# A change to a kernel

A Trainium2 kernel in raw Bass. Each change is traced through the code before it is run; then its result is given, and at the end why.

## The inputs

From the reference program:

~~~python
D_MODEL = 1024
BATCH = 1
SEQ = 1024
DEPTH = 1
DEC_BATCH = 8
DEC_SEQ = 8
PAST_LEN = 2048
PAGE_SIZE = 128
ATTN_HEADS = 8
HEAD_DIM = 64
ATTN_WIDTH = ATTN_HEADS * HEAD_DIM
N_KV_HEADS = 2
KV_GROUP = ATTN_HEADS // N_KV_HEADS
IDX_HEADS = 8
IDX_DIM = 64
INDEX_TOPK = 256
ROPE_THETA = 500000.0
Q_BLOCK = 128
CONV_CH = D_MODEL - ATTN_WIDTH
CONV_WIDTH = 31
D_FF = 4 * D_MODEL
RMS_EPS = 1e-6
LN_EPS = 1e-5
IN_SIZES = (ATTN_WIDTH, N_KV_HEADS * HEAD_DIM, N_KV_HEADS * HEAD_DIM,
            IDX_HEADS * IDX_DIM, IDX_DIM, IDX_HEADS, CONV_CH, CONV_CH)
D_IN = sum(IN_SIZES)
kernel_name = 'hymba_conformer_dsa_decoder_step'
_drawn_inputs = setup_inputs
def setup_inputs(seed: int = 0) -> dict:
    key = jax.random.key(seed)
    ks = jax.random.split(key, 24)
    n_pages = PAST_LEN // PAGE_SIZE
    n_used = DEC_BATCH * n_pages
    n_pool = n_used + n_used // 4
    nrm = jax.random.normal
    f32 = jnp.float32
    page_table = jax.random.permutation(ks[0], n_pool)[:n_used].reshape(DEC_BATCH, n_pages).astype(jnp.int32)
    return {
        'x_prompt': nrm(ks[1], (BATCH, SEQ, D_MODEL), f32),
        'x_sample': nrm(ks[2], (DEC_BATCH, DEC_SEQ, D_MODEL), f32),
        'cache_k': nrm(ks[3], (DEPTH, n_pool, PAGE_SIZE, N_KV_HEADS, HEAD_DIM), f32),
        'cache_v': nrm(ks[4], (DEPTH, n_pool, PAGE_SIZE, N_KV_HEADS, HEAD_DIM), f32),
        'cache_idx_k': nrm(ks[5], (DEPTH, n_pool, PAGE_SIZE, IDX_DIM), f32),
        'state_conv': 0.5 * nrm(ks[6], (DEPTH, DEC_BATCH, CONV_WIDTH - 1, CONV_CH), f32),
        'page_table': page_table,
        'norm_mix_pre': 1.0 + 0.05 * nrm(ks[7], (DEPTH, D_MODEL), f32),
        'w_in': nrm(ks[8], (DEPTH, D_MODEL, D_IN), f32) * D_MODEL ** -0.5,
        'conv_dw_w': nrm(ks[9], (DEPTH, CONV_WIDTH, CONV_CH), f32) * CONV_WIDTH ** -0.5,
        'conv_dw_b': 0.02 * nrm(ks[10], (DEPTH, CONV_CH), f32),
        'conv_ln_g': 1.0 + 0.05 * nrm(ks[11], (DEPTH, CONV_CH), f32),
        'conv_ln_b': 0.02 * nrm(ks[12], (DEPTH, CONV_CH), f32),
        'w_out': nrm(ks[13], (DEPTH, ATTN_WIDTH + CONV_CH, D_MODEL), f32) * (ATTN_WIDTH + CONV_CH) ** -0.5,
        'norm_mix_post': 1.0 + 0.05 * nrm(ks[14], (DEPTH, D_MODEL), f32),
        'norm_mlp_pre': 1.0 + 0.05 * nrm(ks[15], (DEPTH, D_MODEL), f32),
        'w_up': nrm(ks[16], (DEPTH, D_MODEL, D_FF), f32) * D_MODEL ** -0.5,
        'w_down': nrm(ks[17], (DEPTH, D_FF, D_MODEL), f32) * D_FF ** -0.5,
        'norm_mlp_post': 1.0 + 0.05 * nrm(ks[18], (DEPTH, D_MODEL), f32),
    }
def setup_inputs(seed=0):
    import zlib
    import numpy as np
    out = dict(_drawn_inputs(seed))
    spreads = {}
    factors = {'conv_ln_b': 3.777}
    for name, (base, spread) in spreads.items():
        noise = np.random.default_rng([zlib.crc32(name.encode()), seed]).standard_normal(out[name].shape)
        drawn = base * np.exp(spread * noise) if base else spread * noise
        out[name] = __import__('jax').numpy.asarray(drawn.astype(out[name].dtype))
    for name, factor in factors.items():
        out[name] = (out[name] * factor).astype(out[name].dtype)
    return out
~~~

## The kernel

This version passes the check below. Parts that the changes do not touch are left out, as marked.

~~~python
from contextlib import ExitStack
import numpy as np
import concourse.bass as bass
from concourse import mybir
F32 = mybir.dt.float32
BF16 = mybir.dt.bfloat16
U32 = mybir.dt.uint32
I32 = mybir.dt.int32
ALU = mybir.AluOpType
ACT = mybir.ActivationFunctionType
AX_X = mybir.AxisListType.X
P = 128
D = 1024
KC = D // P
SEQ = 1024
NB = 8
NT = 8
T = SEQ + NB * NT
RT = SEQ // P + 1
PAST = 2048
# ... lines 21 to 24 left out
HD = 64
NH = 8
NKV = 2
GRP = NH // NKV
# ... lines 29 to 40 left out
SCALE = HD ** -0.5
# ... lines 42 to 124 left out
def phase_project(nc, st, sem, sb_in, ps, bank, m, a, out):
    identf, hT, wslot, gvec, neghalf = m["identf"], m["hT"], m["w"], m["gvec"], m["neghalf"]
# ... lines 127 to 168 left out
    s_z = sem("p_z")
# ... lines 170 to 183 left out
    s_s = sem("p_s")
# ... lines 185 to 215 left out
    with nc.Block() as block:
        @block.sync
        def _(sp):
# ... lines 219 to 221 left out
            sp.dma_start(identf[:], a["identf"]).then_inc(s_first, 16)
# ... lines 223 to 244 left out
        def _(pool):
# ... lines 246 to 279 left out
            def rotate(u):
# ... lines 281 to 293 left out
                nc.gpsimd.tensor_tensor(x1, t[0], t[1], ALU.subtract).then_inc(s_ro, 1)
# ... lines 295 to 309 left out
        def _(act):
# ... lines 311 to 317 left out
            def normalise(i):
                n = rows_of(i)
                act.wait_ge(s_rs, i + 1)
                nc.scalar.activation(x[0:n, i % XB, :], x[0:n, i % XB, :], ACT.Copy,
                                     scale=rstd[0:n, i:i + 1]).then_inc(s_xn, 1)
            def take_z(u):
                g, i = units[u]
                n = rows_of(i)
                act.wait_ge(s_z, u + 1)
# ... lines 327 to 334 left out
                nc.scalar.copy(z[0:n, u % 2, 0:GRP_COLS[g]], src[0:n, 0:GRP_COLS[g]]).then_inc(s_ze, 1)
            def take_pages(e):
                act.wait_ge(s_kt, e + 1)
                pr, q = e // (NPG // 4), e % (NPG // 4)
                nc.scalar.copy(kiS[pr][:, q * 512:(q + 1) * 512], bank[2 + e % 2]).then_inc(s_ke, 1)
# ... lines 340 to 347 left out
            for k, (i, h) in enumerate(steps):
# ... lines 349 to 351 left out
                act.wait_ge(s_s, k + 1)
# ... lines 353 to 355 left out
            for q, (c, s, n, pr) in enumerate(ssteps):
                k = len(steps) + q
                act.wait_ge(s_s, k + 1)
# ... lines 359 to 364 left out
        def _(pe):
# ... lines 366 to 380 left out
            def project(u):
# ... lines 382 to 390 left out
                last.then_inc(s_z, 1)
# ... lines 392 to 419 left out
            for k, (i, h) in enumerate(steps):
# ... lines 421 to 428 left out
                last.then_inc(s_s, 1)
# ... lines 430 to 441 left out
            for q, (c, s, n, pr) in enumerate(ssteps):
# ... lines 443 to 445 left out
                nc.tensor.matmul(bank[4 + q % 4][:, 0:n], bqi[:, pr, :, :, :].rearrange("p a h t -> p (a h t)"),
                                 keys, start=True, stop=True).then_inc(s_s, 1)
# ... lines 448 to 451 left out
        def _(dve):
# ... lines 453 to 462 left out
            def take_t(u):
# ... lines 464 to 468 left out
                if g == 0 and i == RT - 1:
                    dve.wait_ge(s_zero, 1)
                    for h2 in range(2):
                        for b2 in range(2):
                            rows = src[h2 * HD:(h2 + 1) * HD, :, :].rearrange("p c (r b t) -> p r c b t", b=2, t=NT)
# ... lines 474 to 484 left out
                elif g == 1:
                    nc.vector.tensor_copy(kiH[0:HD, cols], src[0:HD, 0, :])
                    nc.vector.tensor_copy(kiH[HD:P, cols], src[0:HD, 0, :])
                    if i == RT - 1:
                        rows = src[0:HD, 0, :].rearrange("p (r b t) -> p r b t", b=2, t=NT)
                        for b2 in range(2):
                            nc.vector.tensor_copy(kiN[b2 * HD:(b2 + 1) * HD, :, :], rows[:, :, b2, :])
# ... lines 492 to 495 left out
                    last = nc.vector.tensor_tensor(kiL[0:HD, cols], src[0:HD, 0, :], kiH[0:HD, cols], ALU.subtract)
# ... lines 497 to 537 left out
def phase_select(nc, st, sem, sb_in, ps, bank, m, a, out):
    identf, hT, wslot, gvec = m["identf"], m["hT"], m["w"], m["gvec"]
# ... lines 540 to 605 left out
    s_t = sem("s_t")
# ... lines 607 to 611 left out
    s_z = sem("s_z")
# ... lines 613 to 625 left out
    def tie_sources(j):
        n, sc, mk = sets[j]
        if j < NSET - 1:
            return [(slice(0, sc.shape[1]), sc)]
        return [(slice(0, PAST), sc[:, 0:PAST].rearrange("n (r p) -> n p r", r=RUN)), (slice(PAST, KEYS), sc[:, PAST:])]
    def tie_targets(j):
        n, sc, mk = sets[j]
        if j < NSET - 1:
            return [(slice(0, sc.shape[1]), mk)]
        return [(slice(0, PAST), mk[:, 0:PAST].rearrange("n (r p) -> n r p", r=RUN)), (slice(PAST, KEYS), mk[:, PAST:])]
# ... lines 636 to 650 left out
    with nc.Block() as block:
        @block.sync
        def _(sp):
# ... lines 654 to 673 left out
            for h in range(2):
                cs2 = slice(2 * h, 2 * h + 2)
# ... lines 676 to 701 left out
        def _(pool):
# ... lines 703 to 707 left out
            for q, (n, c) in enumerate(uunits):
                t0, w = TCH[n]
                pool.wait_ge(s_g, q + 1)
                wp = min(w, SEQ - t0)
# ... lines 712 to 731 left out
            def rotate(i):
# ... lines 733 to 746 left out
                nc.gpsimd.tensor_tensor(x1, t[0], t[1], ALU.subtract).then_inc(s_ro, 1)
# ... lines 748 to 760 left out
            pool.wait_ge(s_z, RT)
            for kv in range(NKV):
                nc.gpsimd.memset(kL[(1 - kv) * HD:(2 - kv) * HD, kv, :].bitcast(F32), 0.0)
        @block.scalar
        def _(act):
            def take_history(e):
# ... lines 767 to 771 left out
                nc.scalar.copy(dst[:, :, :, 0, 2:PH], src[:, :, :, 0:PH - 2])
                for c in range(CC):
                    last = nc.scalar.copy(dst[:, c, :, 1:XS - 1, :],
                                          src[:, c, :, PH - 2:HIST].rearrange("p b (x s) -> p b x s", s=PH))
                last.then_inc(s_te, 1)
            def take_turn(i):
                n = rows_of(i)
                act.wait_ge(s_tq, i + 1)
                nc.scalar.activation(m["qT"][:, :, i * P:i * P + n],
                                     bank[i % 2].rearrange("p (c t) -> p c t", c=4)[:, :, 0:n], ACT.Copy,
                                     scale=SCALE).then_inc(s_tqe, 1)
            def take_q(i):
                n = rows_of(i)
                act.wait_ge(s_z, i + 1)
                if i >= 3:
                    act.wait_ge(s_tq, i - 2)
                nc.scalar.copy(z[0:n, i % 3, :], bank[2 + EVENTS.index(("q", i)) % 6][0:n, 0:QC]).then_inc(s_ze, 1)
            def take_u(q):
                n, c = uunits[q]
                t0, w = TCH[n]
                wp = min(w, SEQ - t0)
                b0 = 2 + 2 * (q % 3)
# ... lines 794 to 796 left out
                nc.scalar.activation(gate[:, q % 2, 0:w], bank[b0 + 1][:, 0:w], ACT.Sigmoid)
                nc.scalar.copy(ua[:, q % 2, 0:w], bank[b0][:, 0:w]).then_inc(s_g, 1)
            def take_conv(k):
# ... lines 800 to 802 left out
                nc.scalar.copy(up[:, g0:g0 + ng, 0:SEQ // PH], src[:, :, 0:SEQ // PH])
                late = src[:, :, SEQ // PH:].rearrange("p g (b x) -> p g b x", x=XS)[:, :, :, XS - 1]
                nc.scalar.copy(up[:, g0:g0 + ng, SEQ // PH:XO], late).then_inc(s_ce, 1)
# ... lines 806 to 820 left out
            nc.scalar.copy(tail[0:HIST, 0, :], bank[0][0:HIST, :]).then_inc(s_te, 1)
            act.wait_ge(s_tr, HEV + 2)
            nc.scalar.copy(tail[0:SROWS, 1, :], bank[1][0:SROWS, :]).then_inc(s_te, 1)
# ... lines 824 to 827 left out
            def scale_masks():
                act.wait_ge(s_cnt, COUNTS)
                for j in TIE_ORDER:
                    mk = sets[j][2]
                    nc.scalar.activation(mk, mk, ACT.Copy, scale=BIG, bias=-BIG).then_inc(s_ms, 1)
# ... lines 833 to 842 left out
            act.wait_ge(s_z, RT)
            for kv in range(NKV):
                for half in (kv, 1 - kv):
                    nc.scalar.copy(kH[half * HD:(half + 1) * HD, kv, :], kT[kv * HD:(kv + 1) * HD, 0:SEQ]).then_inc(s_kh, 1)
        @block.tensor
        def _(pe):
            def turn_history():
                pe.wait_ge(s_h, 16)
                for e in range(HEV):
                    r = NB // HEV * HIST
                    for c in range(CC):
                        last = nc.tensor.transpose(bank[e][:, c * P:c * P + r], hist[0:r, e, c * P:(c + 1) * P],
                                                   identf[0:r, 0:r])
                    last.then_inc(s_tr, 1)
            def turn_q(i):
# ... lines 858 to 861 left out
                for c in range(GRP):
                    last = nc.tensor.transpose(bank[i % 2][:, c * P:c * P + n], z[0:n, i % 3, c * P:(c + 1) * P],
                                               identf[0:n, 0:n])
# ... lines 865 to 878 left out
            def turn_new_rows():
                pe.wait_ge(s_um, len(uunits))
                pe.wait_ge(s_te, HEV)
                for c in range(CC):
                    last = nc.tensor.transpose(bank[0][0:HIST, c * P:(c + 1) * P], ulast[:, c, :], identf[:])
                last.then_inc(s_tr, 1)
                for c in range(CC):
                    last = nc.tensor.transpose(bank[1][0:SROWS, c * P:(c + 1) * P], unew[:, c, :], identf[:])
# ... lines 887 to 893 left out
            def project_q(e, i):
# ... lines 895 to 899 left out
                last.then_inc(s_z, 1)
# ... lines 901 to 923 left out
        def _(dve):
            dve.wait_ge(s_c, 16 * CONSTS)
            for i in range(SEQ // P):
# ... lines 927 to 935 left out
            nc.vector.tensor_reduce(eye[:], identf[:].rearrange("p (s c) -> p c s", c=CG), AX_X, ALU.add).then_inc(s_eye, 1)
# ... lines 937 to 992 left out
            nc.vector.tensor_scalar(need[:], count[:], -1.0, float(TOPK), ALU.mult, ALU.add).then_inc(s_t, 1)
            dve.wait_ge(s_t, 1)
            dve.wait_ge(s_u, len(uunits))
            dve.wait_ge(s_iw, 16 * 4)
            for q, j in enumerate(TIE_ORDER):
# ... lines 998 to 1004 left out
                last.then_inc(s_t, 1)
                dve.wait_ge(s_t, 3 * q + 2)
                nc.vector.tensor_tensor_scan(order[0:n, 0:w], tie[q % 2][0:n, 0:w], tie[q % 2][0:n, 0:w], 0.0, ALU.add,
                                             ALU.max).then_inc(s_t, 1)
                dve.wait_ge(s_t, 3 * q + 3)
                nc.vector.scalar_tensor_tensor(out=tie[q % 2][0:n, 0:w], in0=order[0:n, 0:w], scalar=need[0:n, j:j + 1],
                                               in1=tie[q % 2][0:n, 0:w], op0=ALU.is_le, op1=ALU.mult).then_inc(s_t, 1)
                dve.wait_ge(s_t, 3 * q + 4)
# ... lines 1013 to 1017 left out
            for kv in range(NKV):
                rows = slice(kv * HD, (kv + 1) * HD)
                dve.wait_ge(s_kh, 2 * kv + 1)
                nc.vector.tensor_tensor(kL[rows, kv, :], kT[rows, 0:SEQ], kH[rows, kv, :], ALU.subtract)
def phase_attend(nc, st, sem, sb_in, ps, bank, m, a, out):
    gvec, neghalf = m["gvec"], m["neghalf"]
    conv = m["moT"][:, CC:KC, :]
    identf, moT, mask, maskS = m["identf"], m["moT"], m["mask"], m["maskS"]
    kH, kL, s_ow, s_co = m["kH"], m["kL"], m["s_ow"], m["s_co"]
    qT, kT, v, repb = m["qT"], m["kT"], m["v"], m["repb"]
    NPAIR = NB // 2
    NBLK = SEQ // P
# ... lines 1030 to 1037 left out
    kpT = sb_in(st, "kpT", [P, 2, PAST])
    vnew = sb_in(st, "vnew", [NT, NB, P])
    bq = sb_in(st, "bq", [P, NB, NKV, GRP, NT])
    probS = sb_in(st, "probS", [P, KEYS])
    late = sb_in(st, "late", [P, 2 * NKV * SEQ])
    sm = sb_in(st, "sm", [P, 3, NPAIR])
    aoS = sb_in(st, "aoS", [P, 2, P])
    ones = sb_in(st, "ones", [P, P])
    lnv = sb_in(st, "lnv", [P, 2, RT])
    rwide = sb_in(st, "rwide", [P, GRP * P])
    with ExitStack() as prompt:
        qS = sb_in(prompt, "qS", [P, 2, NKV, GRP, P], F32R)
    with ExitStack() as sample:
# ... lines 1051 to 1057 stand in the diff
    gate = late[:, NST:NST + CC * 384].rearrange("p (c t) -> p c t", c=CC)
    spread = late[:, NST + CC * 384:NST + CC * 384 + 3 * P].rearrange("p (q t) -> p q t", t=P)
    ln_wide = bank[7][:, 0:384]
    ln_var = bank[7][:, 384:384 + RT]
    s_c = sem("a_c")
    s_vn = sem("a_vn")
    s_z = sem("a_z")
    s_bq = sem("a_bq")
    s_kp = [sem(f"a_kp{i}") for i in range(2)]
    s_vp = [sem(f"a_vp{i}") for i in range(2)]
    s_s = sem("a_s")
    s_m = sem("a_m")
    s_p = sem("a_p")
    s_t = sem("a_t")
    s_e = sem("a_e")
    s_o = sem("a_o")
    s_ri = sem("a_ri")
    s_am = sem("a_am")
    s_qh = sem("a_qh")
    s_ql = sem("a_ql")
# ... lines 1078 to 1093 left out
    s_var = sem("a_var")
    s_ve = sem("a_ve")
    s_rs = sem("a_rs")
    s_dg = sem("a_dg")
    s_bc = sem("a_bc")
    s_nm = sem("a_nm")
    s_y = sem("a_y")
# ... lines 1101 to 1109 stand in the diff
            i = heads[j - LAG][0]
            turns += [(j - LAG, b0, min(4, i + 1 - b0)) for b0 in range(0, i + 1, 4)]
# ... lines 1112 to 1117 stand in the diff
    ln_tiles = [[i for i in range(RT) if t0 <= i * P < t0 + w] for t0, w in TCH]
    with nc.Block() as block:
        @block.sync
        def _(sp):
            sp.wait_ge(s_ow, 16 * 4 * PH)
            sp.dma_start(conv[:, 2:4, :].rearrange("p c (o x) -> p c o x", o=PH), m["by_time"][:, 2:4, :, :]
                         ).then_inc(s_co, 16)
            sp.dma_start(ones[:], a["ones"]).then_inc(s_c, 16)
            for b in range(NB):
                sp.dma_start(vnew[:, b, :], v[b * NT:(b + 1) * NT, RT - 1, :]).then_inc(s_vn, 16)
        @block.gpsimd
        def _(pool):
            def load(cache, dst, b, s):
                pool.indirect_dma_start(out=dst, out_offset=None,
                                        in_=cache.rearrange("a (q r) c -> (a q) (r c)", r=RUN),
                                        in_offset=bass.IndirectOffsetOnAxis(ap=page_row[:, b:b + 1], axis=0)
                                        ).then_inc(s, 16)
            nc.gpsimd.memset(bq[:], 0.0).then_inc(s_z, 1)
            for b in range(2):
                load(a["cache_k"], kpage[:, b, :], b, s_kp[b])
            for b in range(4):
# ... lines 1139 to 1144 stand in the diff
                r = rows_of(tiles[-1])
                if r < P:
                    nc.gpsimd.tensor_tensor(lnv[0:r, 1, tiles[-1]:tiles[-1] + 1], lnv[0:r, 0, tiles[-1]:tiles[-1] + 1],
                                            neghalf[0:r, :], ALU.pow)
                    tiles = tiles[:-1]
                cols = slice(tiles[0], tiles[-1] + 1)
                nc.gpsimd.tensor_tensor(lnv[:, 1, cols], lnv[:, 0, cols], neghalf[:].broadcast_to([P, len(tiles)]),
                                        ALU.pow).then_inc(s_rs, 1)
            def load_keys(pr):
                for b in (2 * pr, 2 * pr + 1):
                    pool.wait_ge(s_kt, NPG // 4 * (b - 1))
                    load(a["cache_k"], kpage[:, b % 2, :], b, s_kp[b % 2])
            load_keys(1)
            for k in range(NPAIR):
                if 1 <= k < NPAIR - 1:
                    pool.wait_ge(s_so, k)
                    for b in (2 * k + 2, 2 * k + 3):
                        load(a["cache_v"], vpage[(k + 1) % 2][:, b % 2, :], b, s_vp[(k + 1) % 2])
# ... lines 1163 to 1167 left out
        def _(act):
            def take_turn(e):
                j, b0, nb = turns[e]
                act.wait_ge(s_t, e + 1)
                if j >= 4:
                    act.wait_ge(s_o, j // 2 - 1)
                nc.scalar.copy(probT[:, j // 2 % 2, j % 2, b0:b0 + nb, :],
                               bank[4 + e % 2].rearrange("p (b t) -> p b t", t=P)[:, 0:nb, :]).then_inc(s_e, 1)
            def take_wide(r):
                act.wait_ge(s_t, wide_turn[r] + 1)
# ... lines 1178 to 1191 stand in the diff
                    n = P * (i + 1)
                    act.wait_ge(s_m, j + 1)
# ... lines 1194 to 1209 stand in the diff
                if b >= 2 and q == 0:
                    act.wait_ge(s_ss, b // 2)
                nc.scalar.copy(kpT[:, b % 2, q * 512:(q + 1) * 512], bank[5 + e % 2]).then_inc(s_ke, 1)
            def squares(n):
                t0, w = TCH[n]
                act.wait_ge(s_cen, n + 1)
                if n >= 1:
                    act.wait_ge(s_var, n)
                nc.scalar.activation(sq[:, :, 0:w], conv[:, :, t0:t0 + w], ACT.Square).then_inc(s_sq, 1)
            def swish(n):
                t0, w = TCH[n]
                act.wait_ge(s_nm, n + 1)
                for c in range(CC):
# ... lines 1223 to 1227 left out
                    nc.scalar.activation(gate[:, q % CC, 0:w], y, ACT.Sigmoid, scale=g, bias=b)
                    nc.scalar.activation(y, y, ACT.Identity, scale=g, bias=b).then_inc(s_y, 1)
            def exponentials(k):
# ... lines 1231 to 1233 left out
                else:
                    act.wait_ge(s_e, len(turns))
                nc.scalar.activation(probS[:], ps[:, 0:5, :].rearrange("p b n -> p (b n)")[:, 0:KEYS], ACT.Exp,
                                     bias=sm[:, 0, k:k + 1], accum_out=sm[:, 1, k:k + 1]).then_inc(s_sp, 1)
            act.wait_ge(s_t, len(turns))
# ... lines 1239 to 1254 left out
        def _(pe):
            def scores(j):
                i, g, kv = heads[j]
                if j % NH == 0:
                    pe.wait_ge(s_ql, 2 * (j // NH + 1))
                if j >= 2:
                    pe.wait_ge(s_m, j - 1)
                q = qS[:, j // NH % 2, kv, g, :]
                for c, (s, n) in enumerate(key_chunks(P * (i + 1))):
                    o = bank[2 * (j % 2) + c][:, 0:n]
                    nc.tensor.matmul(o, q, kH[:, kv, s:s + n], start=True, stop=False)
                    last = nc.tensor.matmul(o, q, kL[:, kv, s:s + n], start=False, stop=True)
                last.then_inc(s_s, 1)
            def turn(j):
                pe.wait_ge(s_p, j + 1)
                for e in head_turns[j]:
                    _, b0, nb = turns[e]
                    if e >= 2:
# ... lines 1273 to 1292 stand in the diff
                pe.wait_ge(s_e, e - 1)
                for g in range(GRP):
                    last = nc.tensor.transpose(bank[4 + e % 2][:, g * P:(g + 1) * P], rinv[:, g * P:(g + 1) * P],
                                               identf[:])
                last.then_inc(s_t, 1)
            for j in range(LOOPS):
                if j < NHD:
# ... lines 1300 to 1307 stand in the diff
                for e in range(PT * pr + PT // 2 * half, PT * pr + PT // 2 * (half + 1)):
                    b, q = e // (NPG // 4), e % (NPG // 4)
                    pe.wait_ge(s_kp[b % 2], 16 * (b // 2 + 1))
                    if e >= 2:
                        pe.wait_ge(s_ke, e - 1)
                    if e % PT < 2 and pr >= 2:
                        pe.wait_ge(s_se, SP_TURNS * (pr - 1))
                    for j in range(4):
                        last = nc.tensor.transpose(bank[5 + e % 2][:, j * P:(j + 1) * P],
                                                   kpage[:, b % 2, (4 * q + j) * P:(4 * q + j + 1) * P],
                                                   identf[:])
                    last.then_inc(s_kt, 1)
            def pair_scores(pr):
# ... lines 1321 to 1323 left out
                for c, (s, n) in enumerate(key_chunks(KEYS)):
                    nc.tensor.matmul(bank[c][:, 0:n], repb[:, pr, :], maskS[:, s:s + n], start=True, stop=False,
                                     skip_group_check=True)
                    for b2 in range(2):
                        b = 2 * pr + b2
                        keys = kpT[:, b2, s:s + n] if s < PAST else kT[:, SEQ + b * NT:SEQ + (b + 1) * NT]
# ... lines 1330 to 1333 left out
            def turn_probabilities(pr):
                pe.wait_ge(s_sp, pr + 1)
                pe.wait_ge(s_ke, PT * min(pr + 2, NPAIR))
                for q in range(SP_TURNS):
# ... lines 1338 to 1340 left out
                    for j in range(4 * q, min(4 * q + 4, NPG + 1)):
                        w = P if j < NPG else NT
                        last = nc.tensor.transpose(bank[5 + e % 2][0:w, (j % 4) * P:(j % 4 + 1) * P],
                                                   probS[:, j * P:j * P + w], identf[:])
                    last.then_inc(s_st, 1)
            def pair_values(pr):
                pe.wait_ge(s_se, SP_TURNS * (pr + 1))
                pe.wait_ge(s_vp[pr % 2], 16 * 2 * (pr // 2 + 1))
# ... lines 1349 to 1376 left out
                                                start=(c == 0), stop=(c == CC - 1))
                last.then_inc(s_var, 1)
            def spread_sigma(n):
                pe.wait_ge(s_dg, n + 1)
                for q, i in enumerate(ln_tiles[n]):
                    r = rows_of(i)
                    last = nc.tensor.matmul(ln_wide[:, q * P:q * P + r], ones[0:r, :], spread[0:r, q, 0:r],
# ... lines 1384 to 1396 stand in the diff
                turn_probabilities(k)
                if k >= 1:
                    channel_sums(k - 1)
                if k + 1 < NPAIR:
                    pair_scores(k + 1)
                pair_values(k)
# ... lines 1403 to 1407 left out
                nc.tensor.transpose(bank[7][:, P:2 * P], aoS[:, k % 2, :], identf[:]).then_inc(s_sa, 1)
# ... lines 1409 to 1414 left out
        def _(dve):
            def invert(r):
                dve.wait_ge(s_p, NH * (r + 1))
                if r >= 1:
                    dve.wait_ge(s_t, wide_turn[r - 1] + 1)
                nc.vector.reciprocal(rsmall[:, r % 2, :], rsum[:, r % 2, :]).then_inc(s_ri, 1)
                dve.wait_ge(s_ri, 2 * r + 1)
                nc.vector.tensor_copy(rinv[:].rearrange("p (h d) -> p h d", d=HD),
                                      rsmall[:, r % 2, :].unsqueeze(2).broadcast_to([P, NH, HD])).then_inc(s_ri, 1)
            def place(r):
                i = heads[r * NH][0]
                dve.wait_ge(s_e, wide_turn[r] + 1)
                dve.wait_ge(s_o, GRP * (r + 1))
# ... lines 1428 to 1441 stand in the diff
                    n = P * (i + 1)
# ... lines 1443 to 1457 stand in the diff
                        nc.vector.tensor_scalar(conv[:, c, :], conv[:, c, :], gvec[:, 2 * KC + c:2 * KC + c + 1], None,
# ... lines 1459 to 1465 stand in the diff
                rows = slice(kv * HD, (kv + 1) * HD)
                nc.vector.tensor_copy(bq[rows, :, kv, :, :].rearrange("p b g t -> p g b t"),
                                      qT[rows, :, SEQ:T].rearrange("p g (b t) -> p g b t", t=NT)).then_inc(s_bq, 1)
            def normalise(n):
                t0, w = TCH[n]
                dve.wait_ge(s_bc, n + 1)
# ... lines 1472 to 1482 left out
            def variance(n):
                dve.wait_ge(s_var, n + 1)
                tiles = ln_tiles[n]
                for rows, cols in ((P, slice(tiles[0], min(tiles[-1] + 1, RT - 1))),
                                   (rows_of(RT - 1), slice(RT - 1, tiles[-1] + 1))):
                    if cols.start < cols.stop:
                        last = nc.vector.tensor_scalar(lnv[0:rows, 0, cols], ln_var[0:rows, cols], 1.0 / CCH, LN_EPS,
                                                       ALU.mult, ALU.add)
                last.then_inc(s_ve, 1)
            def on_diagonal(n):
# ... lines 1493 to 1495 left out
                for q, i in enumerate(ln_tiles[n]):
                    r = rows_of(i)
                    last = nc.vector.tensor_scalar(spread[0:r, q, 0:r], identf[0:r, 0:r], lnv[0:r, 1, i:i + 1], None,
# ... lines 1499 to 1512 left out
            for k in range(NPAIR):
                for q in range(SP_TURNS):
# ... lines 1515 to 1518 left out
                    if e == 0:
                        dve.wait_ge(s_o, NHD // NKV)
# ... lines 1521 to 1538 left out
                for kv in range(NKV):
                    rows = slice(kv * HD, (kv + 1) * HD)
                    src = bank[7][rows, P:2 * P].rearrange("p (b k g t) -> p b k g t", b=2, k=NKV, g=GRP)
                    dst = moT[rows, 0:GRP, SEQ + 2 * k * NT:SEQ + 2 * (k + 1) * NT].rearrange(
                        "p g (b t) -> p b g t", b=2)
                    nc.vector.tensor_copy(dst, src[:, :, kv, :, :]).then_inc(s_sf, 1)
# ... lines 1545 to 1549 left out
def phase_out_mlp(nc, st, sem, sb_in, ps, bank, m, a, out):
    identf, moT, gvec, neghalf = m["identf"], m["moT"], m["gvec"], m["neghalf"]
# ... lines 1552 to 1564 left out
    with ExitStack() as rows:
        hrow = sb_in(rows, "hrow", [P, 2, D])
        y = sb_in(rows, "y", [P, 2, D])
        gpost = sb_in(rows, "gpost", [P, D])
        htmp = sb_in(rows, "htmp", [P, 2, 4, P])
# ... lines 1570 to 1572 left out
    with ExitStack() as rows:
        hrow3 = sb_in(rows, "hrow3", [P, 2, D])
        y3 = sb_in(rows, "y3", [P, 2, D])
        gpost3 = sb_in(rows, "gpost3", [P, D])
# ... lines 1577 to 1583 left out
    s_o = sem("o_o")
# ... lines 1585 to 1594 left out
    s_t = sem("o_t")
# ... lines 1596 to 1629 left out
    def unit_used(eng, g, j):
        if g is None:
            eng.wait_ge(s_o, NTC * (j + 1))
# ... lines 1633 to 1636 left out
    with nc.Block() as block:
# ... lines 1638 to 1669 left out
        def _(pool):
            def low(n, par, slot_of):
# ... lines 1672 to 1674 left out
                nc.gpsimd.tensor_tensor(wlo[:, par, :], wraw[:, par, :], whi[:, par, :], ALU.subtract).then_inc(s_wlo, 1)
# ... lines 1676 to 1685 left out
            for n in range(KC + 2):
                low(n, n % 2, (None, n - 2) if n >= 2 else None)
# ... lines 1688 to 1697 left out
            def body(g, first, last):
                for j in range(UPG):
                    if not (last and j >= UPG - 2):
                        low(KC + g * UPG + j + 2, j % 2, (g, j))
# ... lines 1702 to 1705 left out
        def _(act):
            def high(g, j, slot_of):
# ... lines 1708 to 1711 left out
                nc.scalar.copy(whi[:, j % 2, :], wraw[:, j % 2, :]).then_inc(s_whi, 1)
            for c, (t0, w) in enumerate(TCH):
                nc.scalar.copy(xhi[:, 0:CC, t0:t0 + w], moT[:, 0:CC, t0:t0 + w])
                nc.scalar.copy(in_time(xhi, t0, w), by_phase(t0, w)).then_inc(s_mhi, 1)
                if c == 0:
                    high(None, 0, None)
            for n in range(KC):
                high(None, n + 1, (None, n - 1) if n >= 1 else None)
                for c, (t0, w) in enumerate(TCH):
                    b = n * NTC + c
                    act.wait_ge(s_o, b + 1)
                    if n == 0:
                        act.wait_ge(s_mlo, c + 1)
                    nc.scalar.copy(acc[:, n, t0:t0 + w], bank[b % NBK][:, 0:w]).then_inc(s_oe, 1)
            high(None, KC + 1, (None, KC - 1))
            for s in range(RT + 2):
# ... lines 1728 to 1734 left out
                if 1 <= s <= RT:
                    i, r = s - 1, rows_of(s - 1)
                    act.wait_ge(s_x2, i + 1)
                    if i >= 2:
                        act.wait_ge(s_t, 2 * (i - 1))
# ... lines 1740 to 1742 left out
                    nc.scalar.activation(hrow[0:r, i % 2, :], x2[0:r, i, :], ACT.Copy,
                                         scale=stat[0:r, 1, 2, i:i + 1]).then_inc(s_hr, 1)
                if s >= 2:
                    i, r = s - 2, rows_of(s - 2)
                    for half in range(2):
                        act.wait_ge(s_tm, 2 * i + half + 1)
                        nc.scalar.copy(xhi[:, 4 * half:4 * half + 4, i * P:i * P + r],
                                       htmp[:, half, :, 0:r]).then_inc(s_thi, 1)
            def hid_high(g, b):
                f, (t0, w) = b // NTC, TCH[b % NTC]
                act.wait_ge(s_sq, g * UPS + b + 1)
                nc.scalar.copy(hhi[:, f, t0:t0 + w], rel[:, b % 3, 0:w]).then_inc(s_hhi, 1)
# ... lines 1755 to 1779 left out
        def _(pe):
# ... lines 1781 to 1785 left out
            def weights(par, k, col, width):
                s = slice(k * width + col, k * width + col + P)
                return whi[:, par, s], wlo[:, par, s]
            for n in range(KC):
                pe.wait_ge(s_wlo, n + 1)
                for c, (t0, w) in enumerate(TCH):
# ... lines 1792 to 1799 left out
                    last.then_inc(s_o, 1)
            def to_rows(i, src):
                r = rows_of(i)
                for k in range(KC):
                    last = nc.tensor.transpose(both(i)[0:r, k * P:(k + 1) * P], src[:, k, i * P:i * P + r], identf[:])
                return last
            pe.wait_ge(s_oe, OB)
            for s in range(RT + 2):
# ... lines 1808 to 1811 left out
                if s >= 2:
                    i, r = s - 2, rows_of(s - 2)
                    pe.wait_ge(s_hr, i + 1)
                    for half in range(2):
                        if i >= 1:
                            pe.wait_ge(s_tm, 2 * i + half - 1)
                        for c in range(4):
                            k = 4 * half + c
                            last = nc.tensor.transpose(bank[6 + half][:, c * P:c * P + r],
                                                       hrow[0:r, i % 2, k * P:(k + 1) * P], identf[0:r, 0:r])
                        last.then_inc(s_t, 1)
# ... lines 1823 to 1860 left out
        def _(dve):
            for c, (t0, w) in enumerate(TCH):
                dve.wait_ge(s_mhi, c + 1)
                nc.vector.tensor_tensor(xlo[:, 0:CC, t0:t0 + w], moT[:, 0:CC, t0:t0 + w], xhi[:, 0:CC, t0:t0 + w],
                                        ALU.subtract)
                nc.vector.tensor_tensor(in_time(xlo, t0, w), by_phase(t0, w), in_time(xhi, t0, w),
                                        ALU.subtract).then_inc(s_mlo, 1)
            dve.wait_ge(s_g, 16)
            for s in range(RT + 2):
# ... lines 1870 to 1877 left out
                if s >= 2:
                    i, r = s - 2, rows_of(s - 2)
                    for half in range(2):
                        ks = slice(4 * half, 4 * half + 4)
                        dve.wait_ge(s_t, 2 * i + half + 1)
# ... lines 1883 to 1888 left out
                    for half in range(2):
                        ks = slice(4 * half, 4 * half + 4)
                        dve.wait_ge(s_thi, 2 * i + half + 1)
                        nc.vector.tensor_tensor(xlo[:, ks, i * P:i * P + r], htmp[:, half, :, 0:r],
                                                xhi[:, ks, i * P:i * P + r], ALU.subtract).then_inc(s_tlo, 1)
            def hid_low(g, b):
                f, (t0, w) = b // NTC, TCH[b % NTC]
                dve.wait_ge(s_hhi, g * UPS + b + 1)
                nc.vector.tensor_tensor(hlo[:, f, t0:t0 + w], rel[:, b % 3, 0:w], hhi[:, f, t0:t0 + w],
                                        ALU.subtract).then_inc(s_hlo, 1)
# ... lines 1899 to 1927 left out
def _consts():
    f = np.float32
    pos = np.concatenate([np.arange(SEQ), np.tile(PAST + np.arange(NT), NB)]).astype(f)
# ... lines 1931 to 1947 left out
    return {
        "identf": np.eye(P, dtype=f),
# ... lines 1950 to 1961 left out
_OUTS = {
    "y_p": (SEQ, D), "y_s": (NB * NT, D), "k_p": (SEQ, P), "v_p": (SEQ, P), "ki_p": (SEQ, HD),
# ... lines 1964 to 1966 left out
def kernel(**inputs):
# ... lines 1968 to 1972 left out
    q = q.reshape(D, NKV, GRP, HD).transpose(0, 2, 1, 3).reshape(D, 512)
    u = np.stack([ua.reshape(D, CC, P), ub.reshape(D, CC, P)], axis=2).reshape(D, 2 * CCH)
    w_out = g["w_out"][0]
    wo_attn = w_out[:512].reshape(NKV, GRP, HD, D).transpose(1, 0, 2, 3).reshape(512, D)
# ... lines 1977 to 2005 left out
    return (o["y_p"].reshape(1, SEQ, D), o["y_s"].reshape(NB, NT, D),
            o["k_p"].reshape(1, 1, SEQ, NKV, HD), o["v_p"].reshape(1, 1, SEQ, NKV, HD),
            o["ki_p"].reshape(1, 1, SEQ, HD), o["conv_p"].reshape(1, 1, HIST, CCH),
            o["k_s"].reshape(1, NB, NT, NKV, HD), o["v_s"].reshape(1, NB, NT, NKV, HD),
            o["ki_s"].reshape(1, NB, NT, HD), o["conv_s"].reshape(1, NB, HIST, CCH))
~~~

## The check

Each version is built for the chip and then run in the instruction-level simulator with its race detector on. The run must end, and the outputs must be finite and agree with the reference within bounds. A version can fail by a data race, a semaphore race, a deadlock, NaN or inf, wrong values, a read of memory that it has not written, or a refusal by the build. The simulator fills memory that was never written with NaN and refuses most reads of bytes that still belong to an earlier tile.

## Change 1, to the kernel above

~~~diff
--- before.py
+++ after.py
@@ -1051,7 +1051,7 @@
         sq = sb_in(sample, "sq", [P, CC, 384])
     vpage1 = m["up"][:].rearrange("p g x -> p (g x)")[:, 0:2 * RUN * P].rearrange("p (b n) -> p b n", b=2)
     vpage = [vpage0, vpage1]
-    prob = kpT[:].rearrange("p s n -> p (s n)")[:, 0:3 * SEQ].rearrange("p (s n) -> p s n", s=3)
+    prob = kpT[:].rearrange("p s n -> p (s n)").rearrange("p (s n) -> p s n", n=SEQ)
     probT = late[:].rearrange("p (s k b t) -> p s k b t", s=2, k=NKV, b=NBLK)
     NST = (NPG + 1) * P
     probST = late[:, 0:NST].rearrange("p (j t) -> p j t", t=P)
@@ -1101,9 +1101,10 @@
     s_done = sem("a_done")
     heads = [(i, g, kv) for i in reversed(range(NBLK)) for g in range(GRP) for kv in range(NKV)]
     NHD = len(heads)
-    LAG = 2
-    WIDE = NH + LAG + 1
+    LAG = 3
+    WIDE = NH + LAG
     LOOPS = NHD + LAG + 2
+    VAL = LAG + 2
     turns, wide_turn = [], []
     for j in range(LOOPS):
         if LAG <= j < NHD + LAG:
@@ -1112,6 +1113,12 @@
         if j >= WIDE and (j - WIDE) % NH == 0:
             wide_turn.append(len(turns))
             turns.append((j, 0, 0))
+    value_steps = {}
+    for p in range(NHD // 2):
+        nk = heads[2 * p][0] + 1
+        cut = (nk + 1) // 2
+        value_steps[2 * p + VAL] = (p, 0, cut)
+        value_steps[2 * p + VAL + 1] = (p, cut, nk)
     head_turns = [[e for e, t in enumerate(turns) if t[0] == j and t[2]] for j in range(NHD)]
     SP_TURNS = (NPG + 1 + 3) // 4
     PT = 2 * NPG // 4
@@ -1139,6 +1146,21 @@
                 if b == 2:
                     pool.wait_ge(s_ow, 16 * 4 * PH)
                 load(a["cache_v"], vpage[b // 2][:, b % 2, :], b, s_vp[b // 2])
+            def split_query(r):
+                i = heads[r * NH][0]
+                if r >= 2:
+                    pool.wait_ge(s_s, NH * (r - 1))
+                for kv in range(NKV):
+                    rows = slice(kv * HD, (kv + 1) * HD)
+                    nc.gpsimd.tensor_copy(qS[rows, r % 2, kv, :, :], qT[rows, :, i * P:(i + 1) * P]).then_inc(s_qh, 1)
+                for kv in range(NKV):
+                    rows, low = slice(kv * HD, (kv + 1) * HD), slice((1 - kv) * HD, (2 - kv) * HD)
+                    pool.wait_ge(s_qh, NKV * r + kv + 1)
+                    nc.gpsimd.tensor_tensor(qS[low, r % 2, kv, :, :], qT[rows, :, i * P:(i + 1) * P],
+                                            qS[rows, r % 2, kv, :, :], ALU.subtract).then_inc(s_ql, 1)
+            pool.wait_ge(s_ql, NKV)
+            for r in range(1, NBLK):
+                split_query(r)
             def inverse_sigma(n):
                 pool.wait_ge(s_ve, n + 1)
                 tiles = ln_tiles[n]
@@ -1178,14 +1200,10 @@
                 if r >= 1:
                     act.wait_ge(s_am, r)
                 nc.scalar.copy(rwide[:], bank[4 + wide_turn[r] % 2]).then_inc(s_e, 1)
-            def query_high(r):
-                i = heads[r * NH][0]
-                if r >= 2:
-                    act.wait_ge(s_s, NH * (r - 1))
-                for kv in range(NKV):
-                    rows = slice(kv * HD, (kv + 1) * HD)
-                    nc.scalar.copy(qS[rows, r % 2, kv, :, :], qT[rows, :, i * P:(i + 1) * P]).then_inc(s_qh, 1)
-            query_high(0)
+            i0 = heads[0][0]
+            for kv in range(NKV):
+                rows = slice(kv * HD, (kv + 1) * HD)
+                nc.scalar.copy(qS[rows, 0, kv, :, :], qT[rows, :, i0 * P:(i0 + 1) * P]).then_inc(s_qh, 1)
             for j in range(LOOPS):
                 if j < NHD:
                     i, g, kv = heads[j]
@@ -1194,16 +1212,14 @@
                     r = j // NH
                     if j % NH == 0 and r >= 2:
                         act.wait_ge(s_ri, 2 * (r - 1))
-                    nc.scalar.activation(prob[:, j % 3, 0:n], prob[:, j % 3, 0:n], ACT.Exp, scale=-1.0,
+                    nc.scalar.activation(prob[:, j % 4, 0:n], prob[:, j % 4, 0:n], ACT.Exp, scale=-1.0,
                                          bias=mx[:, j % 4:j % 4 + 1],
                                          accum_out=rsum[:, r % 2, g * NKV + kv:g * NKV + kv + 1]).then_inc(s_p, 1)
-                    if j % NH == 2 and r + 1 < NBLK:
-                        query_high(r + 1)
-                if LAG <= j < NHD + LAG:
-                    for e in head_turns[j - LAG]:
+                if LAG <= j + 1 < NHD + LAG:
+                    for e in head_turns[j + 1 - LAG]:
                         take_turn(e)
-                if j >= WIDE and (j - WIDE) % NH == 0:
-                    take_wide((j - WIDE) // NH)
+                if j + 1 >= WIDE and (j + 1 - WIDE) % NH == 0:
+                    take_wide((j + 1 - WIDE) // NH)
             def take_pages(e):
                 act.wait_ge(s_kt, e + 1)
                 b, q = e // (NPG // 4), e % (NPG // 4)
@@ -1273,20 +1289,22 @@
                         pe.wait_ge(s_e, e - 1)
                     for b in range(nb):
                         last = nc.tensor.transpose(bank[4 + e % 2][:, b * P:(b + 1) * P],
-                                                   prob[:, j % 3, (b0 + b) * P:(b0 + b + 1) * P], identf[:])
+                                                   prob[:, j % 4, (b0 + b) * P:(b0 + b + 1) * P], identf[:])
                     last.then_inc(s_t, 1)
-            def values(pair):
+            def values(pair, b0, b1):
                 i, g, _ = heads[2 * pair]
-                pe.wait_ge(s_e, head_turns[2 * pair + 1][-1] + 1)
                 r = pair // GRP
-                if g == 0 and r >= 2:
-                    pe.wait_ge(s_am, r - 1)
-                for b in range(i + 1):
+                if b0 == 0:
+                    pe.wait_ge(s_e, head_turns[2 * pair + 1][-1] + 1)
+                    if g == 0 and r >= 2:
+                        pe.wait_ge(s_am, r - 1)
+                for b in range(b0, b1):
                     for kv in range(NKV):
                         last = nc.tensor.matmul(bank[6 + r % 2][kv * HD:(kv + 1) * HD, g * P:(g + 1) * P],
                                                 v[:, b, kv * HD:(kv + 1) * HD], probT[:, pair % 2, kv, b, :],
                                                 start=(b == 0), stop=(b == i))
-                last.then_inc(s_o, 1)
+                if b0 < b1 == i + 1:
+                    last.then_inc(s_o, 1)
             def widen(r):
                 e = wide_turn[r]
                 pe.wait_ge(s_ri, 2 * (r + 1))
@@ -1300,8 +1318,8 @@
                     scores(j)
                 if LAG <= j < NHD + LAG:
                     turn(j - LAG)
-                if j >= LAG + 2 and j % 2 == 0 and j <= NHD + LAG:
-                    values((j - LAG) // 2 - 1)
+                if j in value_steps:
+                    values(*value_steps[j])
                 if j >= WIDE and (j - WIDE) % NH == 0:
                     widen((j - WIDE) // NH)
             def turn_pages(pr, half):
@@ -1384,13 +1402,14 @@
                                             start=True, stop=True)
                 last.then_inc(s_bc, 1)
             pe.wait_ge(s_e, len(turns))
-            pe.wait_ge(s_p, NHD)
-            pe.wait_ge(s_am, NBLK)
-            pe.wait_ge(s_bq, 2)
-            pe.wait_ge(s_vn, 16 * NB)
+            pe.wait_ge(s_am, NBLK - 1)
             for half in range(2):
                 turn_pages(0, half)
+            pe.wait_ge(s_m, NHD)
+            pe.wait_ge(s_bq, 2)
             pair_scores(0)
+            pe.wait_ge(s_am, NBLK)
+            pe.wait_ge(s_vn, 16 * NB)
             for half in range(2):
                 turn_pages(1, half)
             for k in range(NPAIR):
@@ -1428,14 +1447,12 @@
                 nc.vector.tensor_tensor(moT[:, 0:GRP, i * P:(i + 1) * P],
                                         bank[6 + r % 2].rearrange("p (g t) -> p g t", t=P),
                                         rwide[:].rearrange("p (g t) -> p g t", t=P), ALU.mult).then_inc(s_am, 1)
-            def query_low(r):
-                i = heads[r * NH][0]
-                for kv in range(NKV):
-                    rows, low = slice(kv * HD, (kv + 1) * HD), slice((1 - kv) * HD, (2 - kv) * HD)
-                    dve.wait_ge(s_qh, NKV * r + kv + 1)
-                    nc.vector.tensor_tensor(qS[low, r % 2, kv, :, :], qT[rows, :, i * P:(i + 1) * P],
-                                            qS[rows, r % 2, kv, :, :], ALU.subtract).then_inc(s_ql, 1)
-            query_low(0)
+            i0 = heads[0][0]
+            for kv in range(NKV):
+                rows, low = slice(kv * HD, (kv + 1) * HD), slice((1 - kv) * HD, (2 - kv) * HD)
+                dve.wait_ge(s_qh, kv + 1)
+                nc.vector.tensor_tensor(qS[low, 0, kv, :, :], qT[rows, :, i0 * P:(i0 + 1) * P],
+                                        qS[rows, 0, kv, :, :], ALU.subtract).then_inc(s_ql, 1)
             for j in range(NHD + 6):
                 if j < NHD:
                     i, g, kv = heads[j]
@@ -1443,15 +1460,13 @@
                     dve.wait_ge(s_s, j + 1)
                     if j >= 4:
                         dve.wait_ge(s_p, j - 3)
-                    if j >= 3:
-                        dve.wait_ge(s_t, head_turns[j - 3][-1] + 1)
+                    if j >= 4:
+                        dve.wait_ge(s_t, head_turns[j - 4][-1] + 1)
                     nc.vector.tensor_tensor_reduce(
-                        out=prob[:, j % 3, 0:n],
+                        out=prob[:, j % 4, 0:n],
                         in0=ps[:, 2 * (j % 2):2 * (j % 2) + 2, :].rearrange("p b n -> p (b n)")[:, 0:n],
                         in1=mask[:, MK_OFF[i]:MK_OFF[i] + n], scale=-1.0, scalar=-LOW, op0=ALU.add, op1=ALU.min,
                         accum_out=mx[:, j % 4:j % 4 + 1]).then_inc(s_m, 1)
-                    if j % NH == 3 and j // NH + 1 < NBLK:
-                        query_low(j // NH + 1)
                     if NH <= j < NH + CC:
                         c = j - NH
                         dve.wait_ge(s_co, 16 * (c // 2 + 1))
@@ -1459,7 +1474,7 @@
                                                 ALU.add).then_inc(s_cb, 1)
                 if j >= NH and j % NH == 1:
                     invert(j // NH - 1)
-                if j >= 12 and j % NH == 4:
+                if j >= 13 and j % NH == 5:
                     place(j // NH - 1)
             dve.wait_ge(s_z, 1)
             for kv in range(NKV):
~~~

### Trace

1. The diff, hunk by hunk.
- `prob`: a view of `kpT` with 3 slots of 1024 columns becomes one with `n=SEQ`.
- `LAG` 2→3, `WIDE = NH + LAG`; these shape `turns`, `wide_turn`, `LOOPS`; new `VAL`, which shapes `value_steps`.
- `value_steps`: two steps per pair.
- Pool: `split_query(r)` for r=1..7; it touches `qS`, `qT`, `s_qh`, `s_ql`, `s_s`.
- ACT: `query_high` is reduced to r=0; exp uses `j % 4`; turns are taken one iteration earlier.
- PE: `turn` uses `j % 4`; `values` is split; its call site changes; the waits after the loop are reordered.
- DVE: `query_low` is reduced to r=0; `prob` slot is `j % 4` with `s_t` of head j-4; `place` moves to `j % NH == 5`.

2. Does the fourth `prob` slot fit? `kpT` is `[P, 2, PAST]`, 2·2048 = 4096 columns, and 4096/1024 = 4 slots. No memory is added. The last slot covers `kpT[:, 1, 1024:2048]`, which `take_pages` writes later. ACT runs `act.wait_ge(s_t, len(turns))` after its loop, and every transpose that reads `prob` is counted there.

3. Slot reuse. Head j writes slot j%4 after `s_t` reaches `head_turns[j - 4][-1] + 1`, so the last transposes of head j-4 are over. For j=4 that is head 0. `mx` also has four slots, guarded by `s_p >= j-3`, which means exp of j-4 is complete. Exp waits for `s_m >= j+1`, and the transpose waits for `s_p >= j+1`. RAW and WAR are both covered.

4. Turn list. NHD = 64, LOOPS = 69, WIDE = 11. Heads are turned at index 3..66 and wide turns stand at 11, 19, ..., 67, eight in all. ACT at iteration j takes index j+1, so j = 2..66 covers 3..67 in list order. PE follows the same order: `turn(j-3)` first, then `widen`. The counts `s_t` and `s_e` agree with the list positions.

5. Could taking turns one iteration earlier on ACT lock up? ACT at j runs exp(j), then waits for the PE transposes of head j-2 at PE iteration j+1. PE at j+1 first runs `scores(j+1)`, needing `s_m >= j`, so DVE heads up to j-1. DVE head j-1 needs `s_t` of head j-5 and `s_p` up to j-4, all earlier. `turn(j-2)` needs `s_p >= j-1`, already posted. Its second transpose needs the take two turns before, already issued on ACT. Exp(j) itself needs DVE(j): PE `scores(j)` and head j-4, which PE turned at iteration j-1. No wait points forward.

6. Split `values`. Pair p runs at 2p+5 with (0, cut) and 2p+6 with (cut, nk). Pair 0: nk=8, cut=4, iterations 5 and 6. Middle, pair 14: its row block is r=3, i=4, nk=5, cut=3, iterations 33 and 34. Last, pair 31: i=0, nk=1, cut=1, iterations 67 and 68, with 68 < 69. There `0 < 1 == 1` posts `s_o` in the first step, and the second step has `b0 == b1`, so it posts nothing and never touches `last`. For nk=2 the first step gives `1 == 2` false and the second posts. One `s_o` per pair holds throughout.

7. Is a group left open across iterations harmed? The Trainium skill's PSUM page says a later `first_mm` clears the bits of its bank and quadrants. Between the two steps PE writes at most banks 0 and 1 (scores) and 4 or 5 (turns, wide turn). Banks 6 and 7 receive only `values`, and pair p+1 starts at 2p+7. The two `kv` groups lie on partition halves 0–63 and 64–127, in separate quadrants. The partial sum survives.

8. `probT` reuse. Head 2p is taken on ACT iteration 2p+2 after `s_o >= p-1`, so pair p-2 is finished; its second step is at PE 2p+2, which precedes the transposes at 2p+3. `values` waits for `s_e` of head 2p+1, whose index is 2p+4, taken on ACT iteration 2p+3. The second step needs no new wait, since the first step's wait covers both halves.

9. `widen`, `place` and `s_am`. `widen(r)` at PE 8r+11 needs `invert(r)`, at DVE 8r+9. `place(r)` at DVE 8r+13 needs `s_o >= 4(r+1)`; pair 4r+3 ends at PE 8r+12 at the latest. The last place is at j=69, inside `range(70)`, r=7. `take_wide(r)` needs `s_am >= r`, place(r-1) at DVE 8r+5, before ACT 8r+10. `values` with g=0 at PE 8r+5 needs place(r-2), DVE 8r-3. All earlier.

10. `split_query`. Is `qS` overwritten while read? For r=2 slot 0, `s_s >= 8` says scores 0..7 are complete; r=7 waits for 48, after row block 5 which used slot 1. Slot 1 for r=1 has no earlier reader in this phase. PE needs `s_ql >= 2(r+1)` at j=8r: DVE supplies 2, Pool adds two per r. Pool's loads before it wait only on `s_ow`, filled by DMA.

11. Can `s_qh` or `s_ql` be met by mixed increments? Pool first waits for `s_ql >= 2`, which follows DVE's waits on `s_qh` 1 and 2. Pool's own increments then run 3, 4, 5, ... in order, and `NKV * r + kv + 1` is 3 and 4 for r=1. The wait also separates Pool's copy from the subtraction that reads it.

12. Are the Pool operands legal? All are in SBUF: `qT` `[64, 4, 128]` and `qS` of the same shape. The subtraction takes both inputs on `rows` and writes the other half `low`. The GPSIMD page says each core works on its native 16 partitions; it states no refusal of an output starting on other partitions, so a doubt remains. No printed line settles rounding of an F32R output by Pool, either; `wlo` is formed there by a subtraction, but its dtype is in lines left out.

13. `sq` lies over `qS` through the two stacks. `squares` runs on ACT after `s_t >= len(turns)`, posted by PE after all scores, which follow all Pool writes. Closed.

14. PE after the loop. Page turns write banks 5 and 6. Bank 5's last reader is covered by `s_e >= len(turns)`. Bank 6 belongs to even r, the last being r=6, and `s_am >= 7` covers its place. `pair_scores(0)` writes banks 0 to 4: `s_m >= 64` frees 0 to 3, `s_e` frees 4. `bq` is covered by `s_bq`. `vnew` is first needed in `pair_values`, after the moved `s_vn` wait. Bank 7 is free at `s_am >= 8`, before channel sums and pair values. The dropped `s_p` wait is implied by the transposes, each of which waits for `s_p`. The waits hidden inside `pair_scores` are unchanged.

15. Pool's `load_keys` now comes after `split_query(7)`, which needs `s_s >= 48` from the PE loop. The loop needs nothing from `load_keys`, since it reads no `kpage`. No cycle.

16. No ordering fault was found. The riskiest new access is Pool's rewriting of `qS` slots under PE's reads, closed by `pool.wait_ge(s_s, NH * (r - 1))` and PE's `s_ql` wait. What remains is the Pool operand question of step 12. The forecast is a pass.

Verdict before the run: it passes the check (chance of passing: 82 in 100).

### Result

The version failed with a data race.

~~~text
RaceCondition: Serialization hazard (Pool instruction with Q7 core 4 reading SBUF partitions 64-79 then Pool instruction with Q7 core 0 reading SBUF partitions 64-79): the earlier instruction completes at semaphore $179 >= 16 and engine Pool has only waited for $179 >= 0 when the current instruction issues; two Q7 cores both reading, or both writing, the same 16 SBUF partitions at the same time can corrupt data and hang the Pool engine (seen on trn2 hardware). Make the Pool engine wait for the earlier instruction's completion before it issues the current one.
Earlier instruction:
I-3599 :  PL DMACopy out=[dt.float32@kpage_set:[[4096, 128], [1, 2048]]] in=[dt.float32@in_cache_k_set:[[2048, 1280], [1, 2048]], dt.int32@page_row_set:[[8, 128], [1, 1]], R[Pool_last_index_3597]] queue=qPoolDynamic mode=Copy oob_is_err=True cce_op=AluOpType.bypass single_packet=False ant_dge_precooked=False  update:S[a_kp0]+=16
Current instruction:
I-3618 :  PL TensorCopy out=[dt.float32r@qS_set+132608:[[2048, 64], [1, 512]]] in=[dt.float32@qT_set+279296:[[4352, 64], [1088, 4], [1, 128]]]  update:S[a_qh]++1
~~~

## Trying a fix

The message pairs a Pool load into `kpage`, which reads `page_row` on 128 partitions and adds 16 to `a_kp0`, with the `tensor_copy` in `split_query`. The copy's offset 132608 is 64·2048 + 1024 + 512: partition 64, slot 1, `kv` 1, hence r=1. Cores are counted from the operand's start, so core 0 serves partitions 64-79 there and core 4 serves them in the load. Before `split_query(1)` Pool waits for `s_ql` alone, which orders none of its own loads. The added loop over `split_query` sets this off. The other `cache_k` load, the four `cache_v` loads and the `bq` memset (core 4 writing 64-79) have the same slip. The repair tried here waits for all seven completions before the first half-partition operand. After the loop, a wait for the last subtractions orders the mirror case at `load_keys(1)`.

~~~diff
--- before.py
+++ after.py
@@ -1159,7 +1159,12 @@
                     nc.gpsimd.tensor_tensor(qS[low, r % 2, kv, :, :], qT[rows, :, i * P:(i + 1) * P],
                                             qS[rows, r % 2, kv, :, :], ALU.subtract).then_inc(s_ql, 1)
+            pool.wait_ge(s_z, 1)
+            for b in range(2):
+                pool.wait_ge(s_kp[b], 16)
+                pool.wait_ge(s_vp[b], 16 * 2)
             pool.wait_ge(s_ql, NKV)
             for r in range(1, NBLK):
                 split_query(r)
+            pool.wait_ge(s_ql, NKV * NBLK)
             def inverse_sigma(n):
                 pool.wait_ge(s_ve, n + 1)
~~~

Each awaited load is already issued and needs no compute of this phase, so the waits cannot close a cycle. The counts are 16 per `s_kp`, 32 per `s_vp`, 1 for `s_z` and 16 for `s_ql`. Inside `split_query` cores 0 to 3 keep the same partitions in both halves, so no further pairing arises there. What could still show is a fault this one hid: the subtraction's crossed partitions on Pool, or its F32R output. Chance of passing: 83 in 100.

The patched version passed the check.

The run confirms that the waits before the loop clear the message and that no second fault that this check sees was hidden, the crossed partitions and the F32R output included; the patched version was not run on a chip. The patch cures the fault. It gives up the overlap of `split_query(1)` with the six loads. The last `s_ql` wait repeats an order that `load_keys(1)` already has through `s_kt`, and neither it nor the `s_z` wait was tested alone. The completions are needed before the first Pool operand that starts at partition 64, not before the first half-partition operand: the copy for `kv` 0 starts at partition 0, where cores 0 to 3 keep the partitions that they have in the loads.

## Why change 1 failed

The rule is the message's own: two Q7 cores that both read, or both write, the same 16 partitions need the completion of the earlier Pool instruction between them. Pool's program order is not that completion. In the original kernel the query split ran on ACT and DVE, so no Pool copy starting at partition 64 followed the loads. The hazard is real on trn2: the message says that it can corrupt data and hang the Pool engine.

The trace in hindsight. Step 12 is where it went wrong: it saw operands on `rows` and `low` and rested on "each core works on its native 16 partitions"; the doubt that it kept about their partitions was only whether such an operand would be refused. The cores count from the operand's start, so the native mapping does not hold for a start at 64. Step 10 met the other half, "Pool's loads before it wait only on `s_ow`", but asked only what the loads wait for. Nobody asked whether those loads had finished, though `load` posts a semaphore and no Pool line before `split_query` waits for it.

Step 11 credited a wait inside `split_query` with separating the copy from its subtraction; that wait covers this pair, says nothing of the earlier loads, and stands behind the `kv` 1 copy, too late for the memset. Step 16 then called the rewriting of `qS` the riskiest access and left only the operand question of step 12 open, so its forecast passed over the order between Pool's own instructions.

Step 15 reached no false verdict: after `split_query(7)`, `load_keys(1)` waits on `s_kt`, posted by PE after its scores, which need all of `s_ql`. The slot, turn and value-step counts in steps 2, 4 and 6 recount correctly.

To carry over. When compute moves to Pool with an operand that starts at a partition other than 0, list the Pool instructions still in flight before it and those that follow it, indirect loads and their index reads included, map cores from each operand's start, and find a completion wait or an explicit drain wherever two different cores read, or both write, the same 16 partitions.
